# A change to a kernel

A Trainium2 kernel in Tile. Each change is traced through the code before it is run; then its result is given, and at the end why.

## The inputs

From the reference program:

~~~python
D_MODEL = 1024
BATCH = 1
SEQ = 1024
DEPTH = 1
HEAD_DIM = 64
SSM_WIDTH = 3 * D_MODEL // 8
FFT_WIDTH = D_MODEL // 4
ATT_WIDTH = D_MODEL - SSM_WIDTH - FFT_WIDTH
SSM_GROUP = 16
SSM_GROUPS = SSM_WIDTH // SSM_GROUP
SSM_STATE = 64
FFT_HEADS = FFT_WIDTH // HEAD_DIM
N_Q_HEADS = ATT_WIDTH // HEAD_DIM
N_KV_HEADS = 2
GQA_GROUP = N_Q_HEADS // N_KV_HEADS
KV_WIDTH = N_KV_HEADS * HEAD_DIM
IN_WIDTH = SSM_WIDTH + FFT_WIDTH + ATT_WIDTH + 2 * KV_WIDTH
WINDOW = 128
BLOCK = 128
KV_SPAN = 3 * BLOCK
D_FF = ((8 * D_MODEL // 3 + 255) // 256) * 256
DT_MIN = 1e-3
DT_MAX = 1e-1
RMS_EPS = 1e-6
NEG_INF = -1e30
N_BRANCHES = 4
BRANCH_WIDTH = D_MODEL // N_BRANCHES
LRU_CONV = 4
LRU_BLOCKS = 8
LRU_BLOCK = BRANCH_WIDTH // LRU_BLOCKS
LRU_C = 8.0
POOL_WINDOWS = (2, 4, 8, 16)
POOL_GROUP = BRANCH_WIDTH // len(POOL_WINDOWS)
HGRN_HEADS = 4
HGRN_DK = BRANCH_WIDTH // HGRN_HEADS
HGRN_DV = BRANCH_WIDTH // HGRN_HEADS
HGRN_CHUNK = 64
SCONV_WIDTH = 3
D_FF_2 = 4 * D_MODEL
def setup_inputs(seed=0):
    out = dict(first_inputs(seed))
    for name, value in second_inputs(seed + 1).items():
        if name != "x":
            out[name + "_2"] = value
    return out
def setup_inputs(seed=0):
    import zlib
    import numpy as np
    out = dict(_drawn_inputs(seed))
    spreads = {}
    factors = {'lam_re': 200.0,
     'conv_b': 8.0,
     'lru_b_a_2': 64.0,
     'lru_b_x_2': 30.236,
     'hgrn_norm_2': 14.111,
     'lam_im': 64.0,
     'log_dt': 45.984,
     'b_re': 45.0,
     'b_im': 46.184,
     'c_re': 44.528,
     'c_im': 43.184,
     'lru_conv_b_2': 4.29,
     'pool_scale_2': 3.91}
    for name, (base, spread) in spreads.items():
        noise = np.random.default_rng([zlib.crc32(name.encode()), seed]).standard_normal(out[name].shape)
        drawn = base * np.exp(spread * noise) if base else spread * noise
        out[name] = jnp.asarray(drawn.astype(out[name].dtype))
    for name, factor in factors.items():
        out[name] = (out[name] * factor).astype(out[name].dtype)
    return out
~~~

## The kernel

This version passes the check below. Parts that the changes do not touch are left out, as marked.

~~~python
import math
from contextlib import ExitStack
import numpy as np
import concourse.bacc as bacc
import concourse.bass as bass
import concourse.tile as tile
from concourse import mybir
from concourse.bass_utils import run_bass_kernel_spmd
F32 = mybir.dt.float32
F32R = mybir.dt.float32r
I32 = mybir.dt.int32
BF16 = mybir.dt.bfloat16
AF = mybir.ActivationFunctionType
ALU = mybir.AluOpType
PSUM = bass.MemoryType.PSUM
DRAM = bass.MemoryType.DRAM
P = 128
T = 1024
H = 512
KT = 8
EPS = 1e-6
NG = 24
MAGIC = 12582912.0
# ... lines 24 to 31 left out
PC = {}
# ... lines 33 to 42 left out
NPC = _n
class K:
    pass
def drive(*streams):
    live = [[g, float(n), 0.0, None] for g, n in streams]
    while live:
# ... lines 49 to 51 left out
        try:
            c = next(s[0])
        except StopIteration:
            live.remove(s)
            continue
        if callable(c):
            s[3] = c
        else:
            s[2] += c
def finish(gen):
    drive((gen, 1.0))
class Tagged:
    def __init__(self, pool, bufs):
        self.pool, self.bufs = pool, bufs
    def tile(self, shape, dt, tag, name):
        return self.pool.tile(shape, dt, tag=tag, bufs=self.bufs[tag], name=name)
class Cut:
    def __init__(self, t):
        self.t, self.n = t, 0
    def tile(self, shape, dt, tag=None, name=None):
        o, self.n = self.n, self.n + shape[1]
        t = self.t[:, o:o + shape[1]]
        return t if dt == F32 else t.bitcast(dt)
    def next(self, n):
        return lambda: self.tile([P, n], F32)
def rr(ap):
    return ap.bitcast(F32)
class Weights:
    AHEAD = 1
    def __init__(self, k, src, n, first=0):
        self.k, self.src, self.n = k, src, n
        self.loaded = self.pos = first
        self.parts = {}
    def _prep(self, i, room=None):
        nc, pool = self.k.nc, self.k.wp
        r = pool.tile([P, KT, P], F32, tag="raw", bufs=2, name=f"wraw{i}")
        nc.sync.dma_start(out=r, in_=self.src[i])
        if room:
            hi, lo = (room(F32R).rearrange("p (m c) -> p m c", c=P) for _ in range(2))
        else:
            hi = pool.tile([P, KT, P], F32R, tag="whi", bufs=3, name=f"whi{i}")
            lo = pool.tile([P, KT, P], F32R, tag="wlo", bufs=3, name=f"wlo{i}")
        nc.scalar.copy(hi, r)
        nc.vector.tensor_tensor(out=lo, in0=r, in1=rr(hi), op=ALU.subtract)
        self.parts[i] = (hi, lo)
    def next(self, n=1, room=None):
        while self.loaded < min(self.pos + n + self.AHEAD, self.n):
            self._prep(self.loaded, room if self.pos + 2 <= self.loaded < self.pos + n else None)
            self.loaded += 1
        out = [self.parts.pop(self.pos + j) for j in range(n)]
        self.pos += n
        return out if n > 1 else out[0]
def mm3(nc, ps, rhs, halves, first=True, last=True):
    cut = lambda h: h if isinstance(h, slice) else S2H[h]
    n = len(rhs)
    for i, (wh, wl, xh, xl) in enumerate(rhs):
        a, z = first and i == 0, last and i == n - 1
        for h in halves:
            nc.tensor.matmul(ps(h), lhsT=wh, rhs=xh[:, cut(h)], start=a, stop=False)
        for h in halves:
            nc.tensor.matmul(ps(h), lhsT=wh, rhs=xl[:, cut(h)], start=False, stop=False)
        for h in halves:
            nc.tensor.matmul(ps(h), lhsT=wl, rhs=xh[:, cut(h)], start=False, stop=z)
def lin(k, ps, wsub, act, halves=(0, 1)):
    hi, lo = wsub
    mm3(k.nc, ps,
        [(hi[:, i], lo[:, i], act[0][i], act[1][i]) for i in range(KT)], halves)
def new_act(k):
    hi = [k.ap.tile([P, T], F32R, tag=f"ah{i}", name=f"acth{i}") for i in range(KT)]
    lo = [k.ap.tile([P, T], F32R, tag=f"al{i}", name=f"actl{i}") for i in range(KT)]
    return hi, lo
def split(k, hi, lo, x):
    k.nc.scalar.copy(hi, x)
    k.nc.vector.tensor_tensor(out=lo, in0=x, in1=rr(hi), op=ALU.subtract)
def rsqrt(V, r, ms, t):
    M, Ad = ALU.mult, ALU.add
    V.tensor_scalar(out=r.bitcast(I32), in0=ms.bitcast(I32), scalar1=-0.5, scalar2=float(0x5F3759DF), op0=M, op1=Ad)
    for _ in range(3):
        newton(V, r, ms, t)
def newton(V, r, ms, t):
    M, Ad = ALU.mult, ALU.add
    V.scalar_tensor_tensor(out=t, in0=r, scalar=-0.5, in1=r, op0=M, op1=M)
    V.tensor_tensor(out=t, in0=t, in1=ms, op=M)
    V.scalar_tensor_tensor(out=r, in0=t, scalar=1.5, in1=r, op0=Ad, op1=M)
def row_rstd(k, srcs):
    nc, V = k.nc, k.nc.vector
    n = len(srcs)
    st = k.sm.tile([P, 4, 2], F32, tag="st", bufs=4, name="st")
    ss, ms, r, t = (st[:, j, 0:n] for j in range(4))
    for j, s in enumerate(srcs):
        nc.scalar.activation(k.bd["junk"](), s, AF.Square, accum_out=ss[:, j:j + 1])
    nc.scalar.activation(t, ss, AF.Sqrt, scale=1.0 / T, bias=k.eps)
    V.tensor_scalar(out=ms, in0=ss, scalar1=1.0 / T, scalar2=EPS, op0=ALU.mult, op1=ALU.add)
    V.reciprocal(out=r, in_=t)
    newton(V, r, ms, t)
    return r
def post_pair(k, ys, xs, gg, dst):
    nc, V = k.nc, k.nc.vector
    r = row_rstd(k, ys)
    for j, y in enumerate(ys):
        V.scalar_tensor_tensor(out=y, in0=y, scalar=r[:, j:j + 1], in1=gg, op0=ALU.mult, op1=ALU.mult)
        V.tensor_tensor(out=y, in0=y, in1=xs[j], op=ALU.add)
        nc.sync.dma_start(out=dst[j], in_=y)
def scaled_T(k, ys, ps_of):
    nc = k.nc
    r = row_rstd(k, ys)
    dg = []
    for j in range(2):
        dg.append(k.bd["dg"]())
        nc.scalar.mul(dg[j], k.ident, r[:, j:j + 1])
    for q in range(2):
        ps = ps_of()
        for i in range(4):
            kt = 4 * q + i
            for j in range(2):
                nc.tensor.matmul(ps[:, i, j * P:(j + 1) * P], lhsT=ys[j][:, kt * P:(kt + 1) * P], rhs=dg[j], start=True, stop=True)
        for i in range(4):
            yield 4 * q + i, ps[:, i]
def pre_pair(k, ys, pr, A, sh, act):
    nc, V = k.nc, k.nc.vector
    o = slice(pr * 256, pr * 256 + 256)
    for kt, ps in scaled_T(k, ys, lambda: k.pmm.tile([P, 4, 256], F32, tag="pmm", name="ps_tr")):
        hi, lo = act[0][kt][:, o], act[1][kt][:, o]
        a = A[:, kt:kt + 1]
        if sh is None:
            nc.scalar.activation(hi, ps, AF.Copy, scale=a)
            V.scalar_tensor_tensor(out=lo, in0=ps, scalar=a, in1=rr(hi), op0=ALU.mult, op1=ALU.subtract)
        else:
            u = k.bd["u"]()
            nc.scalar.activation(u, ps, AF.Identity, scale=a, bias=sh[:, kt:kt + 1])
            split(k, hi, lo, u)
class Boundary:
    def __init__(self, k, src, dst, gg, A, sh, act):
        self.k, self.src, self.dst, self.gg_row, self.A, self.sh, self.act = k, src, dst, gg, A, sh, act
        self.xs = {}
    def load(self, tt):
        if tt < 8:
            self.xs[tt] = self.k.bd["xl"]()
            self.k.nc.sync.dma_start(out=self.xs[tt], in_=self.src[tt])
    def start(self):
        self.gg = self.k.bd["gg"]()
        self.k.nc.sync.dma_start(out=self.gg, in_=self.gg_row)
        self.load(0)
        self.load(1)
    def row(self, Y, tt):
# ... lines 197 to 199 left out
        elif tt % 2:
            t = (tt - 1, tt)
        else:
            return
        ys = [Y[i] for i in t]
        post_pair(k, ys, [self.xs[i] for i in t], self.gg, [self.dst[i] for i in t])
        for i in t:
            self.load(i + 2)
        if self.act is not None:
            pre_pair(k, ys, tt // 2, self.A, self.sh, self.act)
def rows(k, parts, lhs, tt, ps, start=True, stop=True):
    nc = k.nc
    o = slice(tt * P, (tt + 1) * P)
    n = len(parts)
    for i in range(n):
        a, z = start and i == 0, stop and i == n - 1
        wh, wl = (a_.rearrange("p m c -> p (m c)") for a_ in parts[i])
        xh, xl = (a_[:, o] for a_ in lhs[i])
        for c in range(2):
            nc.tensor.matmul(ps[c], lhsT=xh, rhs=wh[:, S2H[c]], start=a, stop=False)
        for c in range(2):
            nc.tensor.matmul(ps[c], lhsT=xh, rhs=wl[:, S2H[c]], start=False, stop=False)
        for c in range(2):
            nc.tensor.matmul(ps[c], lhsT=xl, rhs=wh[:, S2H[c]], start=False, stop=z)
def rows_sum(k, ps, y, first):
    for c in range(2):
        o = y[:, S2H[c]]
        if first:
            k.nc.scalar.copy(o, ps[c])
        else:
            k.nc.vector.tensor_tensor(out=o, in0=o, in1=ps[c], op=ALU.add)
def row_halves(k):
    return [k.psm.tile([P, H], F32, tag="psm", name="ps_row") for _ in range(2)]
def row_pair(k):
    p = k.pmm.tile([P, T], F32, tag="pmm", name="ps_rows")
    return [p[:, S2H[c]] for c in range(2)]
def rows_group(k, w, lhs, Y, first, bnd=None, n_early=0):
    n = len(lhs)
    parts = w.next(n, k.bd["spare"] if n > 2 else None)
    if bnd is not None:
        bnd.start()
    early = {}
    for tt in range(n_early):
        early[tt] = (row_halves if tt < 2 else row_pair)(k)
        rows(k, parts[:2], lhs[:2], tt, early[tt], stop=False)
    for tt in range(8):
        if tt in early:
            ps = early[tt]
            rows(k, parts[2:], lhs[2:], tt, ps, start=False)
        else:
            ps = row_halves(k)
            rows(k, parts, lhs, tt, ps)
        rows_sum(k, ps, Y[tt], first)
        if bnd is not None:
            bnd.row(Y, tt)
def halves(k, w, act, n=2):
    ws = w.next(n)
    ps = [[k.psm.tile([P, H], F32, tag="psm", name="ps_half") for _ in range(2)] for _ in range(n)]
    for o, h in ((slice(0, 512), 0), (slice(512, 768), 1), (slice(768, 1024), 1)):
        for t in range(n):
            lin(k, lambda _: ps[t][h][:, o.start - h * H:o.stop - h * H], ws[t], act, (o,))
    return ps
def ffn(k, w, n_groups, up, bnd):
    Y = [k.t4.tile([P, T], F32, tag="y4", bufs=KT, name=f"y{m}") for m in range(8)]
    pend = None
    for G in range(n_groups):
        g = [tuple(k.t4.tile([P, T], F32R, tag="g4", bufs=8, name=n) for n in ("ghi", "glo")) for _ in range(2)]
        up(G, g)
        if pend is not None and G < n_groups - 1:
            rows_group(k, w, pend, Y, G == 1)
            pend = None
        pend = (pend or []) + g
    rows_group(k, w, pend, Y, False, bnd, 3)
def ffn1(k, w, act, bnd):
# ... lines 274 to 288 left out
    def up(G, g):
        for j in range(2):
            f = 2 * G + j
            cg, cv = (k.t4.tile([P, T], F32, tag="c4", bufs=4, name=n) for n in ("cg", "cv"))
            if f == 0:
                pg, pv = halves(k, w, act)
            else:
                pg, pv = ([k.pmm.tile([P, T], F32, tag="pmm", name=n)] for n in ("ps_g", "ps_v"))
# ... lines 297 to 304 left out
def ffn2(k, w, act, bnd):
    nc, V = k.nc, k.nc.vector
    def up(G, g):
        first = halves(k, w, act) if G == 0 else None
        for j in range(2):
            r = k.t4.tile([P, T], F32, tag="c4", bufs=4, name="rl")
            if G == 0:
                ps = first[j]
            else:
                ps = [k.pmm.tile([P, T], F32, tag="pmm", name="ps_u")]
# ... lines 315 to 321 left out
def gemv1(k, i, r):
    nc = k.nc
    nc.sync.dma_start(out=r, in_=k.A["wa"][i])
    nc.vector.tensor_tensor_reduce(out=r, in0=r, in1=k.crow, scale=1.0, scalar=0.0, op0=ALU.mult, op1=ALU.add,
                                   accum_out=k.mod[:, i:i + 1])
def mod_rest(k, room):
    V = k.nc.vector
    for i in range(16, 48):
        gemv1(k, i, room(i))
        yield 1.0
    V.tensor_tensor(out=k.mod[:, 16:48], in0=k.mod[:, 16:48], in1=k.pcall("b_ada")[:, 16:48], op=ALU.add)
    V.tensor_tensor(out=k.cols[:, 8:16], in0=modcol(k, 2), in1=k.pcall("g_post_mix"), op=ALU.mult)
    V.scalar_tensor_tensor(out=k.cols[:, 16:24], in0=modcol(k, 4), scalar=1.0, in1=k.pcall("g_pre_ffn"), op0=ALU.add, op1=ALU.mult)
    V.tensor_tensor(out=k.cols[:, 24:32], in0=modcol(k, 5), in1=k.pcall("g_post_ffn"), op=ALU.mult)
    for j, o in ((0, 8), (1, 24)):
        k.nc.sync.dma_start(out=k.rows[j:j + 1].rearrange("a (m p) -> p (a m)", p=P), in_=k.cols[:, o:o + 8])
def modcol(k, i):
    return k.mod[:, 8 * i:8 * i + 8]
def small_exp(k, pool, x, shape, tag, minus_one=False):
    nc, V = k.nc, k.nc.vector
    mk = lambda n: pool.tile(shape, F32, tag=f"{tag}_{n}", name=f"{tag}_{n}")
    n, f, p, e = mk("n"), mk("f"), mk("p"), mk("e")
    ei = pool.tile(shape, I32, tag=f"{tag}_i", name=f"{tag}_i")
# ... lines 345 to 367 left out
NS = 48
def s5_tables(k, sp, tmp):
    nc, V = k.nc, k.nc.vector
    s = sp.tile([P, 3, NS], F32, name="s5s")
    nc.sync.dma_start(out=s, in_=k.A["s5s"].rearrange("p a g d -> p a (g d)"))
    lr, li, ld = s[:, 0], s[:, 1], s[:, 2]
    mk = lambda n, shape=(P, NS): sp.tile(list(shape), F32, name="s5_" + n)
# ... lines 375 to 381 left out
    def reduce(o, n):
        V.tensor_scalar(out=n, in0=o, scalar1=INV2PI, scalar2=MAGIC, op0=M, op1=Ad)
        V.tensor_scalar(out=n, in0=n, scalar1=MAGIC, scalar2=None, op0=Su)
        for c in (C2PI_1, C2PI_2, C2PI_3):
            V.scalar_tensor_tensor(out=o, in0=n, scalar=-c, in1=o, op0=M, op1=Ad)
        V.tensor_scalar(out=o, in0=o, scalar1=3.1415925, scalar2=-3.1415925, op0=ALU.min, op1=ALU.max)
# ... lines 388 to 402 left out
    are, aim = mk("are"), mk("aim")
# ... lines 404 to 408 left out
    u0, u1 = (tmp.tile([P, 8, NS], F32, tag="t2", name=f"s5_u{j}") for j in (0, 1))
    def cmul(ore, oim, a, b, t0, t1):
        tt(t0, a[0], b[0], M)
        tt(t1, a[1], b[1], M)
        tt(ore, t0, t1, Su)
        tt(t0, a[0], b[1], M)
        tt(t1, a[1], b[0], M)
        tt(oim, t0, t1, Ad)
# ... lines 417 to 439 left out
    q = [sp.tile([P, NS, 8], F32, name=f"s5_q{c}") for c in (0, 1)]
# ... lines 441 to 451 left out
    e = [sp.tile([P, NS, 8], F32, name=f"s5_e{c}") for c in (0, 1)]
# ... lines 453 to 455 left out
        pr, pi = (v(pw[:, c], d)[:, :, es] for c in (0, 1))
# ... lines 457 to 460 left out
    return dict(q=q, e=e, r8=r8, w8=w8)
def s5(k, sp, tb, U):
    nc, V = k.nc, k.nc.vector
    M, Ad, Su = ALU.mult, ALU.add, ALU.subtract
    t2 = lambda n: k.t2.tile([P, 512], F32, tag="t2", name="s5" + n)
    ps_ = lambda n, shape=(P, 512): k.ps5.tile(list(shape), F32, tag="psm", name="ps_" + n)
    zs = sp.tile([P, 352], F32, name="c_z")
    nc.sync.dma_start(out=zs, in_=k.A["c_z"])
    jm = sp.tile([P, P], F32, name="c_j")
    nc.sync.dma_start(out=jm, in_=k.A["c_j"])
    kio = sp.tile([P, P], F32, name="c_k")
    nc.sync.dma_start(out=kio, in_=k.A["c_k"])
    def inputs(s, c):
        c.kt = sp.tile([P, 2, 8, 16], F32, tag="kt", bufs=1, name="kt")
        c.cts, c.wvs = [], []
        dd = sp.tile([16, 8, 16], F32, tag="dd", bufs=1, name="dd")
        V.tensor_tensor(out=dd, in0=k.ident[0:16, 0:16].unsqueeze(1).to_broadcast([16, 8, 16]),
                        in1=k.pcall("dskip")[0:16, 8 * s:8 * s + 8].unsqueeze(2).to_broadcast([16, 8, 16]), op=M)
        for b in range(4):
            g0 = 8 * s + 2 * b
            bb = sp.tile([P, 2, 4, 16], F32, tag="bb", bufs=2, name="bb")
            nc.sync.dma_start(out=bb, in_=k.A["s5b"][g0 // 2])
            ct = sp.tile([P, 3, 2, 16], F32, tag="ct", bufs=5, name="ct")
# ... lines 484 to 504 left out
    def within(c):
        c.tm = k.tm([P, 8, 8, 16])
        for hf in range(2):
            tp = ps_("t", (P, 4, P))
            for ii in range(4):
                i = 4 * hf + ii
                for d, off in ((0, 112 + 16 * (7 - i)), (1, 112 - 16 * i)):
                    nc.tensor.matmul(tp[:, ii], lhsT=zs[:, off:off + P], rhs=c.kt[:, d].rearrange("p g c -> p (g c)"),
                                     start=d == 0, stop=d == 1)
            for ii in range(4):
                nc.scalar.copy(c.tm[:, :, 4 * hf + ii], tp[:, ii].rearrange("p (g c) -> p g c", c=16))
            yield 1.0
    def begin(s, c, b, q):
# ... lines 518 to 522 left out
        L3 = sp.tile([P, 4, 192], F32, tag="l3", bufs=2, name="l3")
# ... lines 524 to 548 left out
    def scan(q):
        q.y = t2("y")
        x, y = q.x, q.y
        V.tensor_tensor(out=x, in0=q.cs, in1=q.vp, op=M)
        V.tensor_tensor(out=y, in0=q.sn, in1=q.jp, op=M)
        V.tensor_tensor(out=x, in0=x, in1=y, op=Su)
        for n in range(4):
            o = slice(n * P, (n + 1) * P)
            rv = tb["r8"][:, q.n0 + n:q.n0 + n + 1].to_broadcast([P, P])
            ya, xa = (y[:, o], x[:, o]) if n % 2 == 0 else (y[:, o][:, ::-1], x[:, o][:, ::-1])
            V.tensor_tensor_scan(out=ya, data0=rv, data1=xa, initial=0.0, op0=M, op1=Ad)
        yield 1.0
# ... lines 561 to 594 left out
def fourier(k, fp, y):
    nc, V = k.nc, k.nc.vector
    M, Ad, Su = ALU.mult, ALU.add, ALU.subtract
    ps_ = lambda n, shape=(P, 512): k.pat.tile(list(shape), F32, tag="sc", name="ps_" + n)
# ... lines 599 to 611 left out
    ps = ps_("cw", (P, 2, 2, P))
# ... lines 613 to 630 left out
    AB = [k.scr(0, c).rearrange("p (t e) -> p t e", t=4) for c in range(2)]
# ... lines 632 to 651 left out
        mp = ps_("m", (P, 1))
        for tt in range(4):
            nc.tensor.matmul(mp, lhsT=AB[0][:, tt, t * P:(t + 1) * P], rhs=k.altc, start=tt == 0, stop=False)
        nc.tensor.matmul(mp, lhsT=a5[:, t * P:(t + 1) * P], rhs=alt[:, 0:1], start=False, stop=True)
# ... lines 656 to 661 left out
def attention(k, sp, q, kt, vt):
# ... lines 663 to 667 left out
    nsink = sp.tile([P, 6], F32, name="nsink")
    V.tensor_scalar(out=nsink, in0=sink, scalar1=-1.0, scalar2=None, op0=ALU.mult)
    room = [(5, 0), (5, 1), (6, 0), (6, 1), (0, 0), (0, 1)]
    def begin(n, c):
        c.k0, c.k1 = max(n - 1, 0), min(n + 2, 8)
        c.n, c.nk = n, (c.k1 - c.k0) * P
        sm = sp.tile([P, 4, 6], F32, tag="asm", bufs=3, name="asm")
        c.nm, c.es, c.den, c.rd = (sm[:, j] for j in range(4))
        c.ss = [k.scr(*room[3 * (n % 2) + t])[:, 0:768].rearrange("p (w s) -> p w s", w=2) for t in range(3)]
    def score(c, h):
        t, w = divmod(h, 2)
        n, nk, s = c.n, c.nk, c.ss[t]
        b0 = (c.k0 - n + 1) * P
        o = slice(64 * w, 64 * w + 64)
        ps = k.psm.tile([P, 384], F32, tag="psm", name="ps_s")
        nc.tensor.matmul(ps[:, :nk], lhsT=q[t][o, n * P:(n + 1) * P], rhs=kt[o, c.k0 * P:c.k1 * P], start=True, stop=True)
        V.tensor_tensor_reduce(out=s[:, w, :nk], in0=ps[:, :nk], in1=bias[t][:, w, b0:b0 + nk], scale=1.0,
                               scalar=nsink[:, h:h + 1], op0=ALU.add, op1=ALU.min, accum_out=c.nm[:, h:h + 1])
    def exp(c, h):
        s = c.ss[h // 2][:, h % 2, :c.nk]
        nc.scalar.activation(s, s, AF.Exp, scale=-1.0, bias=c.nm[:, h:h + 1], accum_out=c.den[:, h:h + 1])
        if h == 5:
            V.tensor_tensor(out=c.es, in0=sink, in1=c.nm, op=ALU.add)
            nc.scalar.activation(c.es, c.es, AF.Exp)
    def turn(c, h):
        t, w = divmod(h, 2)
        tp = k.pat.tile([P, 384], F32, tag="sc", name="ps_pt")
        pt = sp.tile([P, 384], F32, tag="pt", bufs=2, name="pt")
        for b in range(c.k1 - c.k0):
            nc.tensor.transpose(tp[:, b * P:(b + 1) * P], c.ss[t][:, w, b * P:(b + 1) * P], k.ident)
        nc.scalar.copy(pt[:, :c.nk], tp[:, :c.nk])
        return pt
    def weigh(c, h, pt):
        nb = c.k1 - c.k0
        w = h % 2
        for b in range(nb):
            nc.tensor.matmul(c.op[:, h], lhsT=pt[:, b * P:(b + 1) * P], rhs=vt[:, c.k0 + b, 64 * w:64 * w + 64], start=b == 0, stop=b == nb - 1)
    def end(c):
        n = c.n
        V.tensor_tensor(out=c.den, in0=c.den, in1=c.es, op=ALU.add)
        V.reciprocal(out=c.rd, in_=c.den)
        os = sp.tile([P, 384], F32, tag="os", bufs=1, name="os")
        V.tensor_tensor(out=os.rearrange("p (h v) -> p h v", h=6), in0=c.op, in1=c.rd.unsqueeze(2).to_broadcast([P, 6, 64]), op=ALU.mult)
        tp = k.pat.tile([P, 3, P], F32, tag="sc", name="ps_ot")
        for t in range(3):
            nc.tensor.transpose(tp[:, t], os[:, t * P:(t + 1) * P], k.ident)
        for t in range(3):
            nc.scalar.copy(q[t][:, n * P:(n + 1) * P], tp[:, t])
# ... lines 716 to 721 left out
    for n in range(8):
# ... lines 723 to 727 left out
        c.op = k.pat.tile([P, 6, 64], F32, tag="o", name="ps_o")
# ... lines 729 to 743 left out
def to_chunks(k, uj, u):
    d = k.dp.tile([8, P, P], F32, tag="uj", bufs=3, name="uj_d")
    k.nc.sync.dma_start(out=d.rearrange("j p k -> p j k"), in_=uj)
    k.nc.sync.dma_start(out=u.rearrange("p g k -> p (g k)"), in_=d.rearrange("j (c g) k -> (j c) (g k)", c=16))
def s5_out(k, U, y):
    nc, V = k.nc, k.nc.vector
    wg = [k.t2.tile([P, 3, P], F32, tag="t2", name="wglu") for _ in range(3)]
    for i in range(3):
        nc.sync.dma_start(out=wg[i], in_=k.A["wglu"][:, i])
    for s in range(3):
        d = k.dp.tile([8, P, P], F32, tag=f"uy{s}", name=f"uy{s}")
        nc.sync.dma_start(out=d.rearrange("j (c g) k -> (j c) (g k)", c=16), in_=U[s].rearrange("p g k -> p (g k)"))
        nc.sync.dma_start(out=U[s], in_=d.rearrange("j p k -> p j k"))
    for m in range(3):
        hi, lo = y(m)
        for h in range(2):
            j = slice(4 * h, 4 * h + 4)
            ps = k.psm.tile([P, 4, P], F32, tag="psm", name="ps_glu")
            for i in range(3):
                nc.tensor.matmul(ps, lhsT=wg[i][:, m], rhs=U[i][:, j], start=i == 0, stop=i == 2)
            sg, o = (k.t2.tile([P, 4, P], F32, tag="t2", name=n) for n in ("sg", "so"))
# ... lines 765 to 768 left out
def start(k, w, act, xp, room):
    nc, V = k.nc, k.nc.vector
    k.bd = dict(junk=lambda: xp.tile([P, T], BF16, name="junk"))
    xs = []
    for tt in range(8):
        x = xp.tile([P, T], F32, name=f"x{tt}")
        nc.sync.dma_start(out=x, in_=k.A["x"][tt])
        xs.append(x)
    nc.sync.dma_start(out=k.crow, in_=k.A["cb"])
    ws = w.next(2)
    for pr in range(4):
        r = row_rstd(k, xs[2 * pr:2 * pr + 2])
        for j in range(2):
            x = xs[2 * pr + j]
            V.tensor_scalar(out=x, in0=x, scalar1=r[:, j:j + 1], scalar2=None, op0=ALU.mult)
    ps = [k.pmm.tile([P, T], F32, tag="pmm", name="ps_z") for _ in range(2)]
    A = k.cols[:, 0:8]
    for kt in range(KT):
        for i in (kt, 8 + kt):
            gemv1(k, i, room())
            V.tensor_tensor(out=k.mod[:, i:i + 1], in0=k.mod[:, i:i + 1], in1=k.pc("b_ada", i), op=ALU.add)
        V.scalar_tensor_tensor(out=A[:, kt:kt + 1], in0=k.mod[:, 8 + kt:9 + kt], scalar=1.0, in1=k.pc("g_pre_mix", kt),
                               op0=ALU.add, op1=ALU.mult)
        for h in range(2):
            pt = k.psm.tile([P, 4, P], F32, tag="psm", name="ps_x")
            for j in range(4):
                nc.tensor.transpose(pt[:, j], xs[4 * h + j][:, kt * P:(kt + 1) * P], k.ident)
            u = xp.tile([P, H], F32, tag="u", bufs=4, name="u")
            nc.scalar.activation(u, pt.rearrange("p a b -> p (a b)"), AF.Identity, scale=A[:, kt:kt + 1], bias=k.mod[:, kt:kt + 1])
            split(k, act[0][kt][:, S2H[h]], act[1][kt][:, S2H[h]], u)
        for t in range(2):
            mm3(nc, lambda h: ps[t][:, S2H[h]], [(ws[t][0][:, kt], ws[t][1][:, kt], act[0][kt], act[1][kt])], (0, 1),
                first=kt == 0, last=kt == KT - 1)
    return ps
def block1_mixer(k, w, boundary):
    nc, tc = k.nc, k.tc
    def tp(n, c, bufs=1, **kw):
        return c.enter_context(tc.tile_pool(name=n, bufs=bufs, reuse_waits="tile", **kw))
    with ExitStack() as c0:
        k.psm = k.ps5 = tp("psm", c0, 4, space=PSUM)
        c_mm, c_left, c_u = ExitStack(), ExitStack(), ExitStack()
        k.pmm = tp("pmm", c_mm, 2, space=PSUM)
        act = new_act(k)
        spa = tp("s5a", c_left)
        k.crow = spa.tile([P, T], F32, name="crow")
        c_wa = ExitStack()
        wa = tp("wa", c_wa)
        room = lambda: wa.tile([P, T], F32, tag="wa", bufs=4, name="wa")
        with ExitStack() as c1:
            first = start(k, w, act, tp("stx", c1), room)
        k.t4 = Tagged(tp("t4", c0, side="right"), dict(t4=8))
        up = tp("s5u", c_u, side="right")
        k.t2 = tp("t2", c_u, 14, side="right")
        U = [up.tile([P, KT, P], F32, name=f"U{s}") for s in range(3)]
        z = []
        def w_in(i):
            if i < 2:
                ps = first[i]
            else:
                ps = k.pmm.tile([P, T], F32, tag="pmm", name="ps_z")
                lin(k, lambda h: ps[:, S2H[h]], w.next(), act)
            t = k.t4.tile([P, T], F32, tag="t4", name=f"z{i}")
            if i < 3:
# ... lines 832 to 834 left out
            elif 5 <= i < 8:
                nc.scalar.mul(t, ps, -0.125)
            else:
                nc.scalar.copy(t, ps)
            z.append(t)
        for i in range(3):
            w_in(i)
        k.tm = lambda s: spa.tile(s, F32, tag="tm", bufs=1, name="tm")
# ... lines 843 to 846 left out
        def y(i):
            if i not in names:
                names[i] = tuple(k.ap.tile([P, T], F32R, tag=t % i, name="act") for t in ("ah%d", "al%d"))
            return names[i]
        def main():
# ... lines 852 to 854 left out
            vt = k.t4.tile([P, KT, P], F32, tag="t4", name="vt")
            for hf in range(2):
                ps = k.pmm.tile([P, 4, P], F32, tag="pmm", name="ps_vt")
                for b in range(4):
                    nc.tensor.transpose(ps[:, b], z[9][:, (4 * hf + b) * P:(4 * hf + b + 1) * P], k.ident)
                nc.scalar.copy(vt[:, 4 * hf:4 * hf + 4], ps)
            c_mm.close()
            k.pat = Tagged(tp("pat", c_mm, space=PSUM), dict(sc=3, o=1))
            k.scr = lambda i, j: k.ap.tile([P, T], F32, tag=("ah%d", "al%d")[j] % i, name="scr")
            yield from fourier(k, z[3:5], y)
            ready.append(1)
            yield from attention(k, sp, z[5:8], z[8], vt)
            c_mm.close()
            k.pmm = tp("pmm_b", c_mm, 2, space=PSUM)
            for t in range(2):
                split(k, *y(5 + t), z[5 + t])
            Y.extend(k.t4.tile([P, T], F32, tag="t4", name=f"y{tt}") for tt in range(8))
            for n in range(2):
                parts, lhs = w.next(2), [y(i) for i in W_OUT_ORDER[2 * n:2 * n + 2]]
                for tt in range(8):
                    ps = row_pair(k)
# ... lines 876 to 878 left out
        def rest():
            yield lambda: ready
            yield from mod_rest(k, lambda i: k.scr(*((7, 0), (7, 1), (1, 1), (1, 0))[i % 2]))
        Y, ready = [], []
        drive((main(), 200.0), (s5(k, sp, tb, U), 160.0), (rest(), 50.0))
        c_left.close()
        out = tp("s5y", c0)
        for i in (7, 0, 1, 2):
            names[i] = tuple(out.tile([P, T], F32R, name=f"s5y{i}{n}") for n in "hl")
        split(k, *y(7), z[7])
        s5_out(k, U, y)
        c_u.close()
        rows_group(k, w, [y(i) for i in W_OUT_ORDER[4:]], Y, False, boundary(tp("bnd", c0)))
        c_mm.close()
def block_diag(k, j):
    t = k.mp.tile([P, 2, P], F32, tag="bd", bufs=2, name=f"bd{j}")
    k.nc.sync.dma_start(out=t, in_=k.A["bd"][:, j])
    return t
def short_conv(k, z):
# ... lines 898 to 900 left out
    for i in range(2):
        t = k.t4.tile([P, T], F32, tag="bt", name="sc_c")
# ... lines 903 to 908 left out
    for i in range(2):
        y = k.t4.tile([P, T], F32, tag="ys", name="sc_y")
# ... lines 911 to 917 left out
def pooling(k, z):
# ... lines 919 to 921 left out
    pinv = k.mp.tile([P, 2, 16], F32, name="pinv")
    nc.sync.dma_start(out=pinv, in_=k.A["c_pinv"])
    out, ds = [], []
    def last():
        for x, d, i in zip(out, ds, (0, 1)):
            for h in (0, 1):
                ps = k.psm.tile([P, H], F32, tag="psm", name="ps_pl")
                nc.tensor.matmul(ps, lhsT=wb[:, i], rhs=d[:, S2H[h]], start=True, stop=True)
                nc.scalar.activation(x[:, S2H[h]], ps, AF.Copy, scale=k.pc("psc", i))
    for i in range(2):
        x = k.t4.tile([P, T], F32, tag="ys", name="pl_x")
        nc.scalar.copy(x, z())
        bufs = [k.t4.tile([P, T], F32, tag="bt", name="pl_s") for _ in range(2)]
# ... lines 935 to 949 left out
def lru_tables(k):
    nc, V = k.nc, k.nc.vector
    M, Ad = ALU.mult, ALU.add
    mp = Cut(k.mp.tile([P, 20], F32, name="lt"))
    mk = lambda n: mp.tile([P, 2], F32)
# ... lines 955 to 971 left out
def lru(k, z, sp4):
# ... lines 973 to 976 left out
    for i in range(2):
        ps = z()
        xc = k.t4.tile([P, T], F32, tag="ys", name="lru_xc")
        nc.scalar.activation(xc, ps, AF.Identity, scale=k.pc("lcw3", i), bias=k.pc("lcb", i))
# ... lines 981 to 984 left out
    for i in range(2):
        t = k.t4.tile([P, T], F32, tag="ys", name="lru_gl")
# ... lines 987 to 989 left out
    for i in range(2):
        xc, g = out[i], []
        for w, b in ((wa, "lba"), (wx, "lbx")):
            t = k.t4.tile([P, T], F32, tag="bt", name="lru_g")
            for h in (0, 1):
                pg = k.psm.tile([P, H], F32, tag="psm", name="ps_lru")
# ... lines 996 to 1001 left out
        w = k.t4.tile([P, T], F32, tag="bt", name="lru_w")
# ... lines 1003 to 1013 left out
def hgrn_bounds(k):
    nc, V = k.nc, k.nc.vector
    mp = Cut(k.mp.tile([P, 10], F32, name="hb"))
    mk = lambda n: mp.tile([P, 2], F32)
# ... lines 1018 to 1028 left out
def hgrn_qk(k, z, first):
# ... lines 1030 to 1032 left out
    mk = lambda n, tag="m4": k.t4.tile([P, T], F32, tag=tag, name="h_" + n)
# ... lines 1034 to 1053 left out
def hgrn_vg(k, z, vt, g):
    nc, V = k.nc, k.nc.vector
    mk = lambda n, tag: k.t4.tile([P, T], F32, tag=tag, name="h_" + n)
    for i in range(2):
        t, v = mk("i", "bt"), k.t4.tile([P, KT, P], F32, tag="m4", name="h_vt")
        nc.scalar.copy(t, z())
        for hf in range(2):
            ps = k.psm.tile([P, 4, P], F32, tag="psm", name="ps_hv")
# ... lines 1062 to 1067 left out
        ps = z()
# ... lines 1069 to 1073 left out
def hgrn(k, q, kk, b, vt, g):
    nc, V = k.nc, k.nc.vector
    M, Ad, Su = ALU.mult, ALU.add, ALU.subtract
    mask = k.mp.tile([P, 7, 64], F32, name="hmask")
    nc.sync.dma_start(out=mask, in_=k.A["c_mask"])
    mi = mask.bitcast(I32)
    t2 = lambda n: k.t2.tile([P, H], F32, tag="t2", name="h" + n)
    sb = [k.mp.tile([P, 2, 64], F32, name=f"hst{j}") for j in range(2)]
# ... lines 1082 to 1084 left out
    qb = [k.t2.tile([P, 4, 2, 64], F32, tag="qb", name="h_qb") for _ in range(2)]
# ... lines 1086 to 1088 left out
    for i in range(2):
        for hf in range(2):
            o = S2H[hf]
            qs, ks, bs = q[i][:, o], kk[i][:, o], b[i][:, o]
            ST = k.t2.tile([P, 2, 4, P], F32, tag="st4", name="h_st")
            for e in range(2):
                r = slice(64 * e, 64 * e + 64)
                ps = k.psm.tile([P, 4, P], F32, tag="psm", name="ps_hd")
# ... lines 1097 to 1101 left out
            for l in range(7):
                w = 64 >> l
                E = t2("E")
# ... lines 1105 to 1117 left out
                ps = k.psm.tile([P, 4, 2, 64], F32, tag="psm", name="ps_hl")
# ... lines 1119 to 1129 left out
            dk = k.mp.tile([P, 4], F32, tag="hdk", bufs=2, name="hdk")
# ... lines 1131 to 1134 left out
            ps = k.psm.tile([P, 4, P], F32, tag="psm", name="ps_hk")
# ... lines 1136 to 1142 left out
            po = k.psm.tile([P, 4, 2, 64], F32, tag="psm", name="ps_ho")
            for c in range(4):
# ... lines 1145 to 1150 left out
                if n < 7:
                    pst = k.psm.tile([P, 2, 64], F32, tag="psm", name="ps_hs")
# ... lines 1153 to 1164 left out
            sm = k.mp.tile([P, 3, 8], F32, tag="hsm", bufs=2, name="hsm")
# ... lines 1166 to 1173 left out
            ps = k.psm.tile([P, 4, P], F32, tag="psm", name="ps_ht")
# ... lines 1175 to 1178 left out
def mixer2(k, w, act, boundary):
    nc, V, tc = k.nc, k.nc.vector, k.tc
    c0 = ExitStack()
    tp = lambda n, c=c0, bufs=1, **kw: c.enter_context(tc.tile_pool(name=n, bufs=bufs, reuse_waits="tile", **kw))
    k.pmm = tp("pmm2", bufs=2, space=PSUM)
    k.psm = tp("psm2", bufs=4, space=PSUM)
    k.t4 = Tagged(tp("m2t4"), dict(m4=8, ys=6, bt=3, sg=4))
    k.mp = tp("m2s")
    def z():
        ps = k.pmm.tile([P, T], F32, tag="pmm", name="ps_z2")
        lin(k, lambda h: ps[:, S2H[h]], w.next(), act)
        return ps
    def gate():
        sg = k.t4.tile([P, T], F32, tag="sg", name="sgate")
        nc.scalar.activation(sg, z(), AF.Sigmoid)
        return sg
    def gates():
        out = []
        for _ in range(4):
            out.append(gate())
            yield 10.4
        return out
    def parts(tag, x):
        hi, lo = (k.t4.tile([P, T], F32R, tag=tag, name=n) for n in ("phi", "plo"))
        split(k, hi, lo, x)
        return hi, lo
    ys, merged = {}, [None] * KT
    def weigh(br, q, sgs, y):
        wh, wl = w.next()
        for j in range(4):
            m, sg = 4 * q + j, sgs[j]
            if merged[m] is None:
                merged[m] = dst = k.t4.tile([P, T], F32, tag="m4", name=f"merged{m}")
            else:
                dst = sg
            for h in (0, 1):
                ps = k.psm.tile([P, H], F32, tag="psm", name="ps_bo")
# ... lines 1216 to 1220 left out
    with ExitStack() as ch:
        k.t2 = Tagged(tp("m2h", ch), dict(t2=5, st4=1, qb=2))
        qkb = hgrn_qk(k, z, first)
        vt, ys[2] = [], []
        sp4 = lru_tables(k)
        got = {}
        def main():
            yield from hgrn_vg(k, z, vt, ys[2])
            ys[3] = yield from short_conv(k, z)
            ys[1], last = yield from pooling(k, z)
            sgs = []
            for j in range(4):
                sgs.append(gate())
                yield 10.4
                if j == 1:
                    last()
            got["sgs"] = sgs
        drive((main(), 167.0), (hgrn(k, *qkb, vt, ys[2]), 50.0))
    k.by = tp("m2y")
    def branch(br, sgs=None):
        y = []
        for i in range(2):
            hi, lo = (k.by.tile([P, T], F32R, tag="by", bufs=4, name=n) for n in ("byh", "byl"))
            split(k, hi, lo, ys[br][i])
            y.append((hi, lo))
        for q in range(2):
            if sgs is None:
                sgs = yield from gates()
            weigh(br, q, sgs, y)
            yield 10.4
            sgs = None
    def lru_():
        ys[0] = yield from lru(k, z, sp4)
    finish(branch(3, got["sgs"]))
    l = lru_()
    for _ in range(4):
        next(l)
    drive((branch(1), 104.0), (l, 2.0))
    finish(branch(0))
    c = branch(2)
    for _ in range(5):
        next(c)
    lhs = [parts("bt" if m == 3 else "ys", merged[m]) for m in range(4)]
    finish(c)
    for m in range(4, KT):
        if m < 6:
            hi, lo = (k.by.tile([P, T], F32R, tag="by", bufs=4, name=n) for n in ("phi", "plo"))
            split(k, hi, lo, merged[m])
            lhs.append((hi, lo))
        else:
            lhs.append(parts("sg", merged[m]))
    Y = [k.t4.tile([P, T], F32, tag="m4", name=f"y{tt}") for tt in range(8)]
    tile_ = lambda tag, n, dt=F32: k.t4.tile([P, T], dt, tag=tag, name=n)
    k.bd = dict(junk=lambda: k.mp.tile([P, T], BF16, name="junk"), dg=Cut(tile_("bt", "dg")).next(P), xl=lambda: tile_("ys", "xl"), gg=lambda: tile_("bt", "gg"),
                spare=lambda dt: tile_("ys", "spare", dt))
    rows_group(k, w, lhs[0:2], Y, True)
    rows_group(k, w, lhs[2:4], Y, False)
    rows_group(k, w, lhs[4:], Y, False, boundary())
    c0.close()
def ffn_order(n_groups, ups, down):
    out = []
    for G in range(n_groups):
        for f in (2 * G, 2 * G + 1):
            out += [("col",) + u(f) for u in ups]
        if G:
            out += [("row", down, 2 * G - 2), ("row", down, 2 * G - 1)]
    return out + [("row", down, 2 * n_groups - 2), ("row", down, 2 * n_groups - 1)]
BRANCHES = [3, 1, 0, 2]
W_OUT_ORDER = [3, 4, 5, 6, 7, 0, 1, 2]
# ... lines 1290 to 1293 left out
    slots = {0: [4, 3, 5, 6, 8, 9, 7, 2], 1: [0, 1]}
# ... lines 1295 to 1302 left out
N_SUB = len(weight_order())
def pack_weights(d):
    out = np.empty((N_SUB, P, KT, P), np.float32)
    for n, (kind, a, b) in enumerate(weight_order()):
        if kind == "col":
            out[n] = d[a][:, b * P:(b + 1) * P].reshape(KT, P, P).transpose(1, 0, 2)
        elif kind == "row":
            out[n] = d[a][b * P:(b + 1) * P].reshape(P, KT, P)
        else:
            w = d["w_branch_2"][a][:, b * H:(b + 1) * H]
            out[n] = w.reshape(2, P, 4, P).transpose(1, 2, 0, 3).reshape(P, KT, P)
    return out
def cols(v):
    v = np.asarray(v, np.float32).reshape(-1)
    return v.reshape(-1, P).T
Q_HEADS = [0, 3, 1, 4, 2, 5]
U_COLS = np.arange(384).reshape(3, 8, 16).transpose(0, 2, 1).reshape(-1)
def pack(i):
# ... lines 1321 to 1335 left out
    def put(name, v):
        o, n = PC[name]
        pc[:, o:o + n] = v
# ... lines 1339 to 1350 left out
    put("hnorm", np.tile(f["hgrn_norm_2"][0], 2)[:, None])
    put("sink", np.broadcast_to(f["sink"][0][Q_HEADS], (P, 6)))
    put("dskip", np.tile(f["d_skip"][0].reshape(NG, 16).T, (8, 1)))
    a["pcol"] = pc
    def dup(v):
        return np.tile(v[0].transpose(2, 1, 0), (2, 1, 1))
# ... lines 1357 to 1361 left out
    cr, ci = (np.tile(f[n][0].transpose(2, 0, 1), (2, 1, 1)) for n in ("c_re", "c_im"))
    a["s5c"] = np.stack([cr, ci], 1).reshape(P, 2, 12, 2, 16).transpose(2, 0, 1, 3, 4)
    a["wglu"] = f["w_glu"][0][U_COLS][:, U_COLS].reshape(3, P, 3, P).transpose(1, 0, 2, 3)
    def blocks(v, n):
        m = P // n
        out = np.zeros((P, v.shape[0] // m, P), np.float32)
        for j in range(v.shape[0]):
            o = (j % m) * n
            out[o:o + n, j // m, o:o + n] = v[j]
        return out
    a["bd"] = np.stack([blocks(f["w_fft"][0], 64), blocks(f["pool_w_2"][0], 64),
                        blocks(f["lru_w_a_2"][0], 32), blocks(f["lru_w_x_2"][0], 32)], 1)
    a.update(constants())
# ... lines 1375 to 1416 left out
def setup(ctx, tc, A):
# ... lines 1418 to 1420 left out
    tp = lambda n, **kw: ctx.enter_context(tc.tile_pool(name=n, bufs=1, **kw))
    cp, k.sm = tp("const"), tp("small")
    k.wp, k.ap, k.dp = tp("wp"), tp("actp"), tp("dram", space=DRAM)
    pcol = cp.tile([P, NPC], F32, name="pcol")
    nc.sync.dma_start(out=pcol, in_=A["pcol"])
    k.pcall = lambda n: pcol[:, PC[n][0]:PC[n][0] + PC[n][1]]
    k.pc = lambda n, i: pcol[:, PC[n][0] + i:PC[n][0] + i + 1]
    k.ident = cp.tile([P, P], F32, name="ident")
    nc.sync.dma_start(out=k.ident, in_=A["c_id"])
    ccol = cp.tile([P, 4], F32, name="ccol")
    nc.sync.dma_start(out=ccol, in_=A["c_col"])
    k.sgn, k.altc, k.pwin = ccol[:, 0:1], ccol[:, 1:2], ccol[:, 2:4]
    k.hpi = cp.tile([P, 1], F32, name="hpi")
    nc.vector.memset(k.hpi, math.pi / 2)
    k.eps = cp.tile([P, 1], F32, name="eps")
    nc.vector.memset(k.eps, EPS)
    k.one = cp.tile([P, 1], F32, name="one")
    nc.vector.memset(k.one, 1.0)
    k.mod = cp.tile([P, 48], F32, name="mod")
    k.cols = cp.tile([P, 32], F32, name="cols")
    return k
def ffn_phase(k, fn, w, act, boundary):
    with ExitStack() as c:
        tp = lambda n, bufs=1, **kw: c.enter_context(k.tc.tile_pool(name=n, bufs=bufs, reuse_waits="tile", **kw))
        k.pmm = tp("pmmf", bufs=2, space=PSUM)
        k.psm = tp("psmf", bufs=4, space=PSUM)
        k.t4 = tp("f4")
        bp = tp("fb")
        k.bd = bound_tiles(bp)
        k.bd["spare"] = lambda dt: k.t4.tile([P, T], dt, tag="c4", bufs=4, name="spare")
        fn(k, w, act, boundary)
def bound_tiles(p, xl=3):
    return dict(junk=lambda: p.tile([P, T], BF16, name="junk"),
                dg=lambda: p.tile([P, P], F32, tag="dg", bufs=4, name="dg"),
                xl=lambda: p.tile([P, T], F32, tag="xl", bufs=xl, name="xl"),
                gg=lambda: p.tile([P, T], F32, name="gg"),
                u=lambda: p.tile([P, 256], F32, tag="u", bufs=2, name="u"),
                spare=lambda dt: p.tile([P, T], dt, tag="spare", bufs=4, name="spare"))
class Later:
    def __init__(self, k, *a, last=False):
        self.k, self.a, self.last, self.act = k, a, last, None
    def start(self):
        self.act = None if self.last else new_act(self.k)
        self.b = Boundary(self.k, *self.a, self.act)
        self.b.start()
    def row(self, Y, tt):
        self.b.row(Y, tt)
def build(tc, A, out):
    with ExitStack() as ctx:
        k = setup(ctx, tc, A)
        w = Weights(k, A["W"], N_SUB)
        x = [A["x"]] + [k.dp.tile([8, P, T], F32, name=f"xr{j}") for j in range(3)] + [out]
        k.rows = k.dp.tile([2, T], F32, name="rows")
        row = lambda j: k.rows[j:j + 1].to_broadcast([P, T])
        b = [Later(k, x[0], x[1], row(0), k.cols[:, 16:24], modcol(k, 3)),
             Later(k, x[1], x[2], row(1), k.pcall("n_mix_pre"), None),
             Later(k, x[2], x[3], A["gr"][0], k.pcall("n_mlp_pre"), None),
             Later(k, x[3], x[4], A["gr"][1], None, None, last=True)]
        def first(pool):
            k.bd = bound_tiles(pool, 2)
            return b[0]
        block1_mixer(k, w, first)
        ffn_phase(k, ffn1, w, b[0].act, b[1])
        mixer2(k, w, b[1].act, lambda: b[2])
        ffn_phase(k, ffn2, w, b[2].act, b[3])
def kernel(**inputs):
    arrays = pack(inputs)
    nc = bacc.Bacc("TRN2", target_bir_lowering=False, num_devices=1)
    A = {n: nc.dram_tensor("in_" + n, a.shape, F32, kind="ExternalInput").ap() for n, a in arrays.items()}
    out = nc.dram_tensor("out", (8, P, T), F32, kind="ExternalOutput").ap()
    with tile.TileContext(nc) as tc:
        build(tc, A, out)
    r = run_bass_kernel_spmd(nc, [{"in_" + n: a for n, a in arrays.items()}], core_ids=[0])
    return np.ascontiguousarray(r.results[0]["out"].reshape(1, T, KT * P))
~~~

## The check

Each version is built for the chip and then run in the instruction-level simulator with its race detector on. The run must end, and the outputs must be finite and agree with the reference within bounds. A version can fail by a data race, a semaphore race, a deadlock, NaN or inf, wrong values, a read of memory that it has not written, or a refusal by the build. The simulator fills memory that was never written with NaN and refuses most reads of bytes that still belong to an earlier tile. Tile gives a tile its slot at its first write; tiles of one tag take their slots in the order in which the code first writes them, while other ready work may be reordered; a deadlock over slots is found when the kernel is built.

## Change 1, to the kernel above

~~~diff
--- before.py
+++ after.py
@@ -72,8 +72,6 @@
         o, self.n = self.n, self.n + shape[1]
         t = self.t[:, o:o + shape[1]]
         return t if dt == F32 else t.bitcast(dt)
-    def next(self, n):
-        return lambda: self.tile([P, n], F32)
 def rr(ap):
     return ap.bitcast(F32)
 class Weights:
@@ -155,16 +153,25 @@
 def scaled_T(k, ys, ps_of):
     nc = k.nc
     r = row_rstd(k, ys)
-    dg = []
+    diag = "dg" in k.bd
+    sc = []
     for j in range(2):
-        dg.append(k.bd["dg"]())
-        nc.scalar.mul(dg[j], k.ident, r[:, j:j + 1])
+        if diag:
+            sc.append(k.bd["dg"]())
+            nc.scalar.mul(sc[j], k.ident, r[:, j:j + 1])
+        else:
+            sc.append(k.bd["z"]())
+            nc.scalar.mul(sc[j], ys[j], r[:, j:j + 1])
     for q in range(2):
         ps = ps_of()
         for i in range(4):
             kt = 4 * q + i
             for j in range(2):
-                nc.tensor.matmul(ps[:, i, j * P:(j + 1) * P], lhsT=ys[j][:, kt * P:(kt + 1) * P], rhs=dg[j], start=True, stop=True)
+                o = ps[:, i, j * P:(j + 1) * P]
+                if diag:
+                    nc.tensor.matmul(o, lhsT=ys[j][:, kt * P:(kt + 1) * P], rhs=sc[j], start=True, stop=True)
+                else:
+                    nc.tensor.transpose(o, sc[j][:, kt * P:(kt + 1) * P], k.ident)
         for i in range(4):
             yield 4 * q + i, ps[:, i]
 def pre_pair(k, ys, pr, A, sh, act):
@@ -805,7 +812,7 @@
     def tp(n, c, bufs=1, **kw):
         return c.enter_context(tc.tile_pool(name=n, bufs=bufs, reuse_waits="tile", **kw))
     with ExitStack() as c0:
-        k.psm = k.ps5 = tp("psm", c0, 4, space=PSUM)
+        k.psm = k.ps5 = tp("psm", c0, 4, space=PSUM, side="right")
         c_mm, c_left, c_u = ExitStack(), ExitStack(), ExitStack()
         k.pmm = tp("pmm", c_mm, 2, space=PSUM)
         act = new_act(k)
@@ -1271,7 +1278,7 @@
             lhs.append(parts("sg", merged[m]))
     Y = [k.t4.tile([P, T], F32, tag="m4", name=f"y{tt}") for tt in range(8)]
     tile_ = lambda tag, n, dt=F32: k.t4.tile([P, T], dt, tag=tag, name=n)
-    k.bd = dict(junk=lambda: k.mp.tile([P, T], BF16, name="junk"), dg=Cut(tile_("bt", "dg")).next(P), xl=lambda: tile_("ys", "xl"), gg=lambda: tile_("bt", "gg"),
+    k.bd = dict(junk=lambda: k.mp.tile([P, T], BF16, name="junk"), z=lambda: tile_("bt", "z"), xl=lambda: tile_("ys", "xl"), gg=lambda: tile_("bt", "gg"),
                 spare=lambda dt: tile_("ys", "spare", dt))
     rows_group(k, w, lhs[0:2], Y, True)
     rows_group(k, w, lhs[2:4], Y, False)
@@ -1451,7 +1458,7 @@
         fn(k, w, act, boundary)
 def bound_tiles(p, xl=3):
     return dict(junk=lambda: p.tile([P, T], BF16, name="junk"),
-                dg=lambda: p.tile([P, P], F32, tag="dg", bufs=4, name="dg"),
+                z=lambda: p.tile([P, T], F32, tag="z", bufs=2, name="z"),
                 xl=lambda: p.tile([P, T], F32, tag="xl", bufs=xl, name="xl"),
                 gg=lambda: p.tile([P, T], F32, name="gg"),
                 u=lambda: p.tile([P, 256], F32, tag="u", bufs=2, name="u"),
@@ -1478,6 +1485,7 @@
              Later(k, x[3], x[4], A["gr"][1], None, None, last=True)]
         def first(pool):
             k.bd = bound_tiles(pool, 2)
+            k.bd["dg"] = lambda: pool.tile([P, P], F32, tag="dg", bufs=4, name="dg")
             return b[0]
         block1_mixer(k, w, first)
         ffn_phase(k, ffn1, w, b[0].act, b[1])
~~~

### Trace

1. The hunks in order.
 - (a) `Cut.next` is deleted; it returned a closure cutting `[P, n]` F32 pieces.
 - (b) `scaled_T` branches on `"dg" in k.bd`. The old branch scales `k.ident` into a `[P,P]` tile and multiplies. The new branch scales `ys[j]` into a `[P,T]` tile from `k.bd["z"]` and transposes 128-column blocks into `ps`.
 - (c) The block 1 `psm` PSUM pool (4 banks) gets `side="right"`.
 - (d) In `mixer2`, `dg` (one `bt` tile cut in eight) becomes `z`, a fresh `bt` tile per call.
 - (e) `bound_tiles` swaps tag `dg` (4 x 512 B) for `z` (2 x 4096 B).
 - (f) `first` adds `dg` back for block 1.

2. Hunk (a): does any caller of `.next(P)` on a `Cut` remain? The printed user was `Cut(tile_("bt", "dg")).next(P)`, replaced in (d). The other `Cut` objects, in `lru_tables` and `hgrn_bounds`, use `mp.tile(...)` in their printed `mk`; part of those bodies is left out. `w.next` belongs to `Weights`. This closes on the printed lines.

3. Which branch does each phase take? `start` sets `k.bd` to junk only and calls `row_rstd`, not `scaled_T`. Then `first(pool)` sets `bound_tiles(pool, 2)` plus `dg`, so block 1 keeps the diagonal. `ffn_phase` makes a new dict, with no `dg`, and `mixer2` another, with `z`. The last `Later` has `act` None, so `pre_pair` is not called in the second FFN phase. Thus `z` is used in ffn1 and mixer2 only, and each dict in use holds the name it looks up. In block 1 the `z` lambda is never called, so it takes no bytes there.

4. Values. `ys[j]` is `[128 tokens, 1024 features]`, and `r[:, j:j+1]` is per token. The old product is `ys_block.T @ diag(r)`: element (f, t) is y[t,f]*r[t]. The new tile holds y[t,f]*r[t], and `transpose(o, sc[j][:, kt*P:(kt+1)*P], k.ident)` puts element (t,f) at (f,t). For q=0, i=0, j=1: kt=0, output `ps[:,0,128:256]`. For q=1, i=3: kt=7, source columns 896..1023. The same numbers land at the same places.

5. Legality of the operands. `sc[j]`, `k.ident` and `ps` are F32, and the TensorE page in the Trainium skill describes a transpose as a matmul with identity going to PSUM. Input is in SBUF, output in PSUM, 128 columns of 512 B. A `[P,4,256]` tile is 4096 B, two banks; each 128-column block stays inside one. Nothing accumulates, so a later start clearing bits costs no earlier block its data. The ACT operand is `nc.scalar.mul` with a per-partition scale, SBUF to SBUF, legal.

6. Does `sc[j]` read `ys[j]` too early? `post_pair` writes `y` twice on VectorE before `pre_pair`, and `row_rstd` then reads the final `y`. Tile tracks the read-after-write dependency on `y` and `r`. The outgoing DMA from `y` only reads it. Closed.

7. Slots in `mixer2`: `bt=3`. `parts("bt" if m == 3 ...)` takes two slots for `phi`, `plo`, last read by `rows_group(k, w, lhs[2:4], Y, False)`. `boundary()` in the third group then starts `gg`, a `bt` tile, held until the post_pair at tt=7. Pair 0 takes `z0`, `z1`: three live tiles, exactly three slots. Pair 1 at tt=3 needs the slots of `z0`, `z1`; they are released by sixteen transposes of pair 0. Does that release wait on anything later? Those transposes need two `pmm` tiles, bufs 2, emptied by ACT and VectorE work of pair 0, coded before pair 1's muls. Pair 3 (tt=7) is the same with `gg` already past its last read. The first z slot may wait for `phi`/`plo`, whose matmuls stand earlier on the PE. No wait leads back, so the cycle question is answered no.

8. First-write order in that tag: formerly the `dg` tile was requested before `gg` but written after it. Now `gg` is requested in `start()` and written by its DMA, then the z tiles. Request order and write order now agree.

9. Slots in ffn1: `z` has two slots of its own in `fb`; pair n+1 waits on pair n's transposes as above. `n_early=3` uses two `psm` pairs and one `pmm` tile at tt=2, which `rows_sum` evacuates before pair 1's `scaled_T` in code order; pair 0 at tt=1 can use the other `pmm` buffer for q=0, and q=1 can wait for an eviction of q=0, which needs q=0's transposes and nothing coded later. The tile count there is unchanged.

10. Space in ffn1, per partition: `wp` 2+3+3 tiles of 4096 = 32768; `actp` sixteen = 65536; `f4` 8+8+4 = 81920; `fb` junk 2048, z 8192, xl 12288, gg 4096 = 26624 (`spare` is redirected to `c4`, and `u` is not called as `sh` is None). Sum 206848. The limit is about 208 KiB, leaving about 6,000 for `const` and `small`. Their size is bounded by the passing `mixer2`: 32768 + 65536 + 21 x 4096 (86016) + `m2h` 10240+4096+4096 (18432) + `m2s` (128+2048+1792+1024+2048 and about 400) near 7440 = 210192, leaving about 2800 for them. So ffn1 needs about 209650, and roughly 3300 remain. The left-out ffn1 lines could hold small tiles, not guessed at.

11. In mixer2 the z tiles add no slot to `bt`, so its total is unchanged.

12. Hunk (c): the 8 banks. `psm` is 4 x 1 bank, `pmm` 2 x 2 = 4; then `pat` 3+1 = 4, then `pmm_b` 4. With `psm` on the right, the left stack holds only `pmm`, `pat`, `pmm_b` in turn, each closed by `c_mm.close()` before the next. The exit of `c0` closes `bnd`, `s5y`, `t4`, then `psm`: last in, first out on either side. `c_u`, also right, closes earlier than `t4`. The later FFN pools place tiles over banks released under Tile's waits. `side="right"` is already used on SBUF pools; the Trainium skill does not say how it applies to PSUM, and nothing printed refuses it.

13. Weighing. Mathematics, names, slots and order close. The riskiest new access is the z write into `bt` under a live `gg`, closed by three slots and the earlier transposes. Remaining risk is ffn1 space and the PSUM side. Forecast: the version passes.

Verdict before the run: it passes the check (chance of passing: 87 in 100).

### Result

The version passed the check.

## Why change 1 passed

A near version deadlocked:

~~~text
DeadlockException: Deadlock detected!
Tile z_3639 (needed by I-3640, InstActivation from kernel.py::166) is waiting for a slot of tag 'z' (without tag= or offset=, a tile's tag is its name) of pool 'bnd' (bufs=1); all of that tag's slots are held by z_3637.
Tile ps_tr_3783 (needed by I-3784, InstMatmult from kernel.py::174) is waiting for a slot of tag 'pmm' of pool 'pmm_b' (bufs=2); all of that tag's slots are held by ps_tr_3641, ps_tr_3666.
Tile whi21_4330 (needed by I-4332, InstTensorCopy from kernel.py::94) is waiting for a slot of tag 'whi' of pool 'wp' (bufs=3); all of that tag's slots are held by whi18_3523, whi19_4146, whi20_4152.
[cut]
~~~

From that version to this one (the hunks that bear on the fault; 4 others are left out):

~~~diff
--- before.py
+++ after.py
@@ -153,11 +151,11 @@
         V.tensor_tensor(out=y, in0=y, in1=xs[j], op=ALU.add)
         nc.sync.dma_start(out=dst[j], in_=y)
-def scaled_T(k, ys, pr, ps_of):
+def scaled_T(k, ys, ps_of):
     nc = k.nc
     r = row_rstd(k, ys)
-    late = pr >= k.bd["late"]
+    diag = "dg" in k.bd
     sc = []
     for j in range(2):
-        if late:
+        if diag:
             sc.append(k.bd["dg"]())
             nc.scalar.mul(sc[j], k.ident, r[:, j:j + 1])
@@ -1281,5 +1279,5 @@
     Y = [k.t4.tile([P, T], F32, tag="m4", name=f"y{tt}") for tt in range(8)]
     tile_ = lambda tag, n, dt=F32: k.t4.tile([P, T], dt, tag=tag, name=n)
-    k.bd = dict(junk=lambda: k.mp.tile([P, T], BF16, name="junk"), late=2, z=lambda: tile_("bt", "z"), dg=Cut(tile_("bt", "dg")).next(P), xl=lambda: tile_("ys", "xl"), gg=lambda: tile_("bt", "gg"),
+    k.bd = dict(junk=lambda: k.mp.tile([P, T], BF16, name="junk"), z=lambda: tile_("bt", "z"), xl=lambda: tile_("ys", "xl"), gg=lambda: tile_("bt", "gg"),
                 spare=lambda dt: tile_("ys", "spare", dt))
     rows_group(k, w, lhs[0:2], Y, True)
@@ -1459,8 +1457,7 @@
         k.bd["spare"] = lambda dt: k.t4.tile([P, T], dt, tag="c4", bufs=4, name="spare")
         fn(k, w, act, boundary)
-def bound_tiles(p, xl=3, z=2, late=2):
+def bound_tiles(p, xl=3):
     return dict(junk=lambda: p.tile([P, T], BF16, name="junk"),
-                late=late, z=lambda: p.tile([P, T], F32, tag="z", bufs=z, name="z"),
-                dg=lambda: p.tile([P, P], F32, tag="dg", bufs=4, name="dg"),
+                z=lambda: p.tile([P, T], F32, tag="z", bufs=2, name="z"),
                 xl=lambda: p.tile([P, T], F32, tag="xl", bufs=xl, name="xl"),
                 gg=lambda: p.tile([P, T], F32, name="gg"),
@@ -1488,5 +1485,6 @@
              Later(k, x[3], x[4], A["gr"][1], None, None, last=True)]
         def first(pool):
-            k.bd = bound_tiles(pool, 2, 1, 1)
+            k.bd = bound_tiles(pool, 2)
+            k.bd["dg"] = lambda: pool.tile([P, P], F32, tag="dg", bufs=4, name="dg")
             return b[0]
         block1_mixer(k, w, first)
~~~

The weakest place is the pair of `z` tiles in `scaled_T`. Both `nc.scalar.mul(sc[j], ys[j], r[:, j:j + 1])` stand before the transposes, which alternate `j` over blocks, so both tiles must live together.

The near version called `bound_tiles(pool, 2, 1, 1)`: `z` had one slot in `bnd`, and `late = pr >= k.bd["late"]` still sent pair 0 of block 1 down the `z` path. The message names this: `z_3639`, written by the mul at `kernel.py::166`, waits for the slot held by `z_3637`. Likely the order of writes within one `ps_tr` tile keeps later reads of `z_3637` behind a transpose that needs `z_3639`. Pair 0's two tiles then hold `pmm`, so `ps_tr_3783` waits, and `whi21_4330` behind it.

Here `k.bd["dg"] = lambda: ...` with `diag = "dg" in k.bd` keeps block 1 on `dg`, with four slots. In ffn1 `z` has `bufs=2`. In `mixer2`, `bt=3` holds `gg` and two `z`; the near version's extra `Cut` tile is gone. The rule, a slot stays held until every access of its tile is done, comes from the message and Tile.

On a chip. No chip run of this version is shown, and a pass in the simulator leaves that open.

The trace in hindsight. The forecast was right. Step 3 decided block 1, since `dg` keeps it off `z`; steps 7 and 9 closed the slot counts elsewhere. Recounted: 206848 bytes for ffn1's listed pools, 210192 for `mixer2`, sixteen transposes per pair, three `bt` tiles for three slots. Step 10 leaned on left-out ffn1 lines and an estimate of about 400 bytes for small tiles; step 12 left open how `side="right"` acts on PSUM. The pass settles both for the build: space sufficed and the side was accepted. The trace named no second fault.

To carry over. When small scaled matrices are replaced by full-width scaled copies, count for each phase how many copies must live together before their last reader finishes, and check that phase's own `bufs` and branch selector.
